# A change to a kernel

A Trainium2 kernel in raw Bass. Each change is traced through the code before it is run; then its result is given, and at the end why.

## The inputs

From the reference program:

~~~python
D_MODEL = 1024
BATCH = 1
SEQ = 512
DEPTH = 1
CHUNK = 64
S5_WIDTH = 512
S5_GROUP = 16
S5_GROUPS = S5_WIDTH // S5_GROUP
S5_STATE = 64
DT_MIN = 1e-3
DT_MAX = 1e-1
MLA_HEADS = 8
QK_NOPE = 64
QK_ROPE = 32
V_HEAD = 64
Q_LORA = 384
KV_LORA = 256
ROPE_THETA = 10000.0
Q_BLOCK = 128
SGU_WIDTH = 512
SGU_GROUPS = 4
SGU_CHUNK = 128
N_BRANCH = 3
BRANCH_WIDTH = 512
FF_HIDDEN = -(-8 * D_MODEL // (3 * 256)) * 256
DEEPNORM_ALPHA = (2 * DEPTH) ** 0.25
DEEPNORM_BETA = (8 * DEPTH) ** -0.25
LN_EPS = 1e-5
RMS_EPS = 1e-6
NEG_INF = -1e30
IN_WIDTHS = (S5_WIDTH, Q_LORA, KV_LORA, QK_ROPE, SGU_WIDTH, SGU_WIDTH, N_BRANCH * D_MODEL)
IN_OFFSETS = tuple(int(o) for o in np.cumsum(IN_WIDTHS)[:-1])
IN_WIDTH = sum(IN_WIDTHS)
_first_inputs = first_inputs
_narrow_inputs = first_inputs
DEPTH_2 = 2
N_MIXERS = 2
N_ATTN_LAYERS = (DEPTH_2 + 1) // 2
N_MLSTM_LAYERS = DEPTH_2 // 2
DIL_CONFIGS = ((128, 1), (512, 4), (2048, 16))
N_GROUPS = len(DIL_CONFIGS)
ATTN_HEADS = 8
def setup_inputs(seed=0):
    out = dict(first_inputs(seed))
    for name, value in second_inputs(seed + 1).items():
        if name != "x":
            out[name + "_2"] = value
    return out
def setup_inputs(seed=0):
    import zlib
    import numpy as np
    out = dict(_drawn_inputs(seed))
    spreads = {}
    factors = {'s5_b_glu': 8.0,
     'attn_norm_2': 8.0,
     'attn_w_in_2': 8.0,
     'attn_w_out_2': 8.0,
     'mlstm_norm_2': 64.0,
     'mlstm_w_in_2': 64.0,
     'mlstm_conv_w_2': 200.0,
     'mlstm_conv_b_2': 200.0,
     'mlstm_ig_bias_2': 200.0,
     'mlstm_fg_bias_2': 200.0,
     'mlstm_head_gain_2': 200.0,
     'mlstm_w_out_2': 64.0,
     'ffn_norm_2': 8.0,
     'ffn_w_in_2': 8.0,
     'ffn_w_out_2': 8.0}
    for name, (base, spread) in spreads.items():
        noise = np.random.default_rng([zlib.crc32(name.encode()), seed]).standard_normal(out[name].shape)
        drawn = base * np.exp(spread * noise) if base else spread * noise
        out[name] = jnp.asarray(drawn.astype(out[name].dtype))
    for name, factor in factors.items():
        out[name] = (out[name] * factor).astype(out[name].dtype)
    return out
~~~

## The kernel

This version passes the check below. Parts that the changes do not touch are left out, as marked.

~~~python
from contextlib import ExitStack
import numpy as np
import concourse.bass as bass
from concourse import mybir
F32 = mybir.dt.float32
F32R = mybir.dt.float32r
I32 = mybir.dt.int32
ALU = mybir.AluOpType
ACT = mybir.ActivationFunctionType
AX = mybir.AxisListType
P = 128
SEQ = 512
TB = SEQ // P
D = 1024
KD = D // P
FF = 2816
FFH = FF // P // 2
# ... lines 18 to 28 left out
RUNS = [("w_proj", 8, 18), ("w_mla_v", 8, 1), ("w_mla_head", 5, 8), ("w_merge_a", 12, 16), ("w_glu", 8, 2),
        ("w_merge_b", 12, 8),
        ("w_mix_out", 8, 8),
        ("w_ff0_in_a", 8, 22), ("w_ff0_out_a", 11, 8), ("w_ff0_in_b", 8, 22), ("w_ff0_out_b", 11, 8),
        ("w_att", 0, 64), ("w_att_out", 8, 8),
# ... lines 34 to 41 left out
COLS = {}
_c = 0
for _name, _n in [("b_ada", 48), ("b_proj", 14), ("b_gate", 24), ("b_glu", 4), ("s5_d", 4), ("q_norm", 3),
# ... lines 45 to 47 left out
    COLS[_name] = _c
    _c += _n
N_COLS = _c
SWAP16 = [(i + 16) % 32 for i in range(32)]
RES = {"mix": 0, "ff0": 1, "att": 3, "ff1": 4, "ml": 6, "ff2": 7}
SQ = {"ln0": 0, "ln1": 1, "att": 2, "ff1": 3, "ml": 4, "ff2": 5, "final": 6}
H_SPLIT = {"mix": 8, "ff0": 16, "att": 24, "ff1": 32, "ml": 40, "head": 48, "ff2": 56}
# ... lines 55 to 62 left out
def pick(a, i):
    if isinstance(i, int):
        return a[:, i, :]
    return a[:, bass.ds(i, 1), :].rearrange("p a b -> p (a b)")
def col(a, i):
    return a[:, i:i + 1] if isinstance(i, int) else a[:, bass.ds(i, 1)]
def two_blocks(nc, t, out):
    ctx = ExitStack()
    with ctx:
        def sb(name, shape, dt=F32):
            return ctx.enter_context(nc.sbuf_tensor(name, shape, dt))
        def bank(name, n=1):
# ... lines 75 to 79 left out
        S = Sems()
# ... lines 81 to 86 left out
        cols = sb("cols", [P, N_COLS])
        ada = sb("ada", [P, 48])
# ... lines 89 to 125 left out
        rot_sum = at(52, "rot_sum", [P, P])
        v_h = rstd[:].rearrange("p (b n) -> p b n", b=TB)
        m_p = [at(52.5 + 2 * i, f"m_p{i}", [P, SEQ]) for i in range(2)]
# ... lines 129 to 152 left out
        merged = [at(16 * i, f"merged{i}", [P, KD, SEQ], F32R) for i in range(2)]
        sig = [at(92 + 2 * i, f"sig{i}", [P, SEQ]) for i in range(2)]
        partial = [at((48, 76)[i], f"partial{i}", [P, 4, SEQ]) for i in range(2)]
        u_hi = at(0, "u_hi", [P, FFH, SEQ], F32R)
        u_lo = at(22, "u_lo", [P, FFH, SEQ], F32R)
        ff_s = at(44, "ff_s", [P, SEQ])
        o_hi = at(0, "o_hi", [P, KD, SEQ], F32R)
        o_lo = at(16, "o_lo", [P, KD, SEQ], F32R)
# ... lines 161 to 194 left out
        gg = bank("gg", 2)
# ... lines 196 to 199 left out
        be = bank("be")
        bf = bank("bf")
        v_banks = [g[0], g[1], be[:], bf[:]]
# ... lines 203 to 206 left out
        def wait(eng, name, value):
            if isinstance(value, int):
                if value > 0:
                    eng.wait_ge(S[name], value)
            else:
                eng.wait_ge(S[name], value)
                if eng is not nc.tensor and eng is not nc.sync:
                    eng.nop(nofuse=True)
# ... lines 215 to 220 left out
        def _(sp):
            def load(name, size, index, u, slot):
                wait(sp, "units_split", u - N_RAW + 1)
                src = t[name][index] if isinstance(index, int) else t[name][bass.ds(index, 1)].rearrange("a p n -> p (a n)")
                sp.dma_start(raw[slot][:, 0:size * P], src).then_inc(S[f"raw_landed{slot}"], 16)
            def load_ada(n, slot, slots=2):
                wait(sp, "ada_used", n + (1 - slots))
                src = t["w_ada"][n] if isinstance(n, int) else t["w_ada"][bass.ds(n, 1)].rearrange("a p k n -> p (a k) n")
# ... lines 229 to 259 left out
        def _(pool):
# ... lines 261 to 279 left out
            def s5_and_merge():
# ... lines 281 to 304 left out
                def chunk(it, last=False):
                    for j in range(4):
# ... lines 307 to 310 left out
                        if not (last and j == 3) and not (isinstance(n, int) and n == 0):
# ... lines 312 to 340 left out
        def _(pe):
            def cols_mm(dst, slot, kb, xs, k0=0, used=True, split_after=None, between=None):
                for k in range(kb):
                    if split_after is not None:
                        pe.wait_ge(S["h_split"], split_after + k + 1)
                    if between is not None:
                        between(k)
                    blk = slice((k0 + k) * P, (k0 + k + 1) * P)
                    pe.matmul(dst, w_hi[slot][:, blk], xs[0][:, k, :], start=k == 0, stop=False)
                    pe.matmul(dst, w_hi[slot][:, blk], xs[1][:, k, :], start=False, stop=False)
                    mm = pe.matmul(dst, w_lo[slot][:, blk], xs[0][:, k, :], start=False, stop=k == kb - 1)
                if used:
                    mm.then_inc(S["units_used"], 1)
                return mm
            def rows_mm(slot, ks, width, xs, first, last, nat=nat):
                for j, k in enumerate(ks):
                    blk = slice(j * width, (j + 1) * width)
                    for b in range(TB):
# ... lines 359 to 362 left out
                        mm = pe.matmul(dst, xs[0][:, k, tok], w_lo[slot][:, blk], start=False,
                                       stop=last and j == len(ks) - 1)
                mm.then_inc(S["units_used"], 1)
            def ready(u):
                pe.wait_ge(S["units_split"], u + 1)
            def token_sums(name):
                for b in range(TB):
                    mm = pe.matmul(be[:, b:b + 1], tb[:, b * P:(b + 1) * P], ones[:, 0:1], start=True, stop=True)
                mm.then_inc(S[name], 1)
            def sum_squares(nth):
                pe.wait_ge(S["sq_added"], nth * 8 + 8)
                token_sums("sq_summed")
            def sum_tokens(nth):
                pe.wait_ge(S["x_summed"], nth)
                token_sums("ln_sum")
            def token_rows(nth):
                pe.wait_ge(S["colv_ready"], nth)
                for b in range(TB):
                    mm = pe.matmul(bf[:, b * P:(b + 1) * P], colv[:, b:b + 1].to_broadcast([P, P]), ident[:],
                                   start=True, stop=True)
                mm.then_inc(S["rows_ready"], 1)
            def residual(name, kb, xs, nth, **first):
                u0 = FIRST[name]
                def pair(i):
                    for s in range(2):
                        ready(i * 2 + (u0 + s))
                        wait(pe, "res_added", i * 2 + (nth * 8 + s - 1))
                        cols_mm(g[(u0 + s) % 2], (u0 + s) % 2, kb, xs, **(first if isinstance(i, int) and s == 0 else {}))
                peeled(pe, 4, pair)
            def feed_forward(n):
# ... lines 393 to 402 stand in the diff
                        cols_mm(g[u0 % 2], u0 % 2, 8, (h_hi, h_lo),
# ... lines 404 to 413 stand in the diff
            for n in range(16):
                mm = pe.matmul(be[:, n:n + 1], ada_sum[:, n * P:(n + 1) * P], ones[:, 0:1], start=True, stop=True)
            mm.then_inc(S["ada_mm"], 1)
            def proj_pair(i):
                for s in range(2):
                    ready(i * 2 + s)
                    wait(pe, "proj_out", i * 2 + (s - 1))
                    cols_mm(g[s], s, 8, (h_hi, h_lo), split_after=0 if isinstance(i, int) and s == 0 else None)
            peeled(pe, 7, proj_pair)
            for n, (dst, src) in enumerate(((bf, ta), (be, tb))):
                pe.wait_ge(S["mla_sq"], n + 1)
                if n == 1:
                    pe.wait_ge(S["ada_1"], 1)
                pe.matmul(dst[:], ones[:], src[:], start=True, stop=True).then_inc(S["mla_sum"], 1)
# ... lines 428 to 441 stand in the diff
            for q in range(4):
                for n in range(TB):
                    mm = pe.matmul(nat[q][:, n * P:(n + 1) * P], vnat[:, n, q * P:(q + 1) * P], sgu_w[:, q, :],
                                   start=True, stop=True)
                mm.then_inc(S["sgu_mm"], 1)
            ready(18)
            pe.wait_ge(S["ckv_split"], 1)
            pe.wait_ge(S["kpe_read"], 1)
            pe.wait_ge(S["ada_2"], 1)
            rows_mm(0, (0, 1), 512, ckvn, True, True, nat=v_banks)
            pe.wait_ge(S["cq_split"], 1)
            pe.wait_ge(S["v_mla_out"], 1)
            pe.wait_ge(S["sgu_out"], 4)
            def mla_in(h, p):
                ready(h + FIRST["w_mla_head"])
                wait(pe, "mla_q_out", h)
                wait(pe, "mla_k_out", h)
                slot = (FIRST["w_mla_head"] + p) % 2
                cols_mm(g[0], slot, 3, cqn, 0, used=False)
                cols_mm(g[1], slot, 2, ckvn, 3)
            def mla_pair(i, last=False):
                def scores(b, p):
                    e, n = i * 8 + (2 * b + p), (b + 1) * P
                    if b == 0:
                        pe.wait_ge(S["mla_q_out"], i * 2 + (p + 1))
                        pe.wait_ge(S["mla_k_out"], i * 2 + (p + 1))
                    wait(pe, "mla_scored", e - 1)
                    pe.matmul([ba, bb][p][:, 0:n], q_t[p][:, b * P:n], k_t[p][:, 0:n], start=True, stop=True)\
                      .then_inc(S["mla_scores"], 1)
                def turn(b, p):
# ... lines 472 to 474 left out
                    for k in range(b + 1):
                        mm = pe.transpose([bc, bd][p][:, k * P:(k + 1) * P], m_p[p][:, k * P:(k + 1) * P], ident[:])
                    mm.then_inc(S["mla_turned"], 1)
                def values(b, p):
# ... lines 479 to 483 left out
                    for k in range(b + 1):
                        mm = pe.matmul(be[64 * p:64 * p + 64, b * P:(b + 1) * P], v_h[:, k, 64 * p:64 * p + 64],
                                       m_pt[p][:, k * P:(k + 1) * P], start=k == 0, stop=k == b)
                    mm.then_inc(S["mla_values"], 1)
# ... lines 488 to 508 left out
                    pe.wait_ge(S["s5_b_staged"], c + 1)
                rows = slice(32 * j, 32 * j + 32)
                wait(pe, "s5_turned", n)
                pe.matmul(ba, s5_bs[rows, 0, :], s5_us[rows, :], start=True, stop=True)
                pe.matmul(bb, s5_bs[rows, 1, :], s5_us[rows, :], start=True, stop=True).then_inc(S["s5_bu"], 1)
            def s5_outputs(n, j, c):
                rows = slice(32 * j, 32 * j + 32)
                if j == 0:
                    pe.wait_ge(S["s5_c_staged"], c + 1)
                    wait(pe, "s5_y_read", c)
                pe.wait_ge(S["s5_hr"], n + 1)
                pe.matmul(bc[rows, :], s5_cs[:, 0, j, :], s5_hr[:], start=True, stop=False)
                pe.wait_ge(S["s5_hi"], n + 1)
                pe.matmul(bc[rows, :], s5_cs[:, 1, j, :], s5_hi[:], start=False, stop=True).then_inc(S["s5_y"], 1)
            def s5_chunk(it, last=False):
                for j in range(4):
                    n = it * 4 + j
                    slot = (FIRST["w_merge_a"] + j) % 2
                    if not (isinstance(n, int) and n == 0):
                        s5_outputs(n - 1, (j - 1) % 4, it if j else it - 1)
                    ready(n + FIRST["w_merge_a"])
                    wait(pe, "gate_sig", n - 1)
                    cols_mm(g[j % 2], slot, 8, (h_hi, h_lo), 0, used=False)
                    if not (last and j == 3):
                        s5_inputs(n + 1, (j + 1) % 4, it if j < 3 else it + 1)
                    wait(pe, "gate_mul", n - 1)
                    cols_mm([be[:], bf[:]][j % 2], slot, 4, (y_mla, y_sgu)[j % 2], 8)
            pe.wait_ge(S["mla_o"], 4)
            s5_inputs(0, 0, 0)
            s5_chunk(0)
            with pe.Fori(1, 3) as it:
# ... lines 540 to 546 stand in the diff
                    ready(u)
# ... lines 548 to 554 stand in the diff
            pe.wait_ge(S["glu_out"], 4)
            u0 = FIRST["w_merge_b"]
            def merge_two(i):
                for s in range(2):
                    ready(i * 2 + (u0 + s))
                    wait(pe, "gate_sig", i * 2 + (15 + s))
                    wait(pe, "gate_mul", i * 2 + (15 + s))
                    cols_mm(g[s], (u0 + s) % 2, 8, (h_hi, h_lo), 0, used=False)
# ... lines 563 to 570 stand in the diff
                sum_squares(SQ[f"ln{nth}"])
                token_rows(2 + 2 * nth)
            layer_norm(0)
            feed_forward(0)
            sum_tokens(2)
            layer_norm(1)
            sum_squares(SQ["att"])
            token_rows(5)
            def project(h, s):
                u0 = FIRST["w_att"]
                ready(h * 8 + (u0 + s))
                wait(pe, "att_copied", h * 6 + (s - 1))
                cols_mm(g[s % 2], (u0 + s) % 2, 8, (h_hi, h_lo),
                        split_after=H_SPLIT["att"] - 8 if isinstance(h, int) and h + s == 0 else None)
            def project_values(h):
                u0 = FIRST["w_att"]
                wait(pe, "att_scored", h * 4)
                wait(pe, "att_pt", h * 4)
                for s in range(2):
                    ready(h * 8 + (u0 + 6 + s))
                    rows_mm((u0 + 6 + s) % 2, range(4 * s, 4 * s + 4), 384, (h_hi, h_lo), s == 0, s == 1)
            def scores(a, p, r):
                if r == 0:
                    pe.wait_ge(S["att_roped"], a * 6 + 6)
                    pe.wait_ge(S["att_v_out"], a + 1)
                wait(pe, "att_scored", a * 4 + r)
                tok = slice(r * P, (r + 1) * P)
                pe.matmul(ba, qk[p][:, 0, tok], qk[p][:, 1, :], start=True, stop=True)
                pe.matmul(bb[:, 0:P], qk[p][:, 2, tok], qk[p][:, 3, tok], start=True, stop=True)
                pe.matmul(bb[:, P:2 * P], qk[p][:, 4, tok], qk[p][:, 5, tok], start=True, stop=True)\
                  .then_inc(S["att_scores"], 1)
            def turn(a, r):
                pe.wait_ge(S["att_norm"], a * 4 + (r + 1))
                wait(pe, "att_pt", a * 4 + r)
                for k in range(6):
                    mm = pe.transpose(bcd[:, k * P:(k + 1) * P], a_p[r % 2][:, k * P:(k + 1) * P], ident[:])
                mm.then_inc(S["att_turned"], 1)
            def values(a, p, r):
                pe.wait_ge(S["att_pt"], a * 4 + (r + 1))
                if r == 0:
                    wait(pe, "att_o", a)
                for k in range(6):
                    v = v_a[p][:, k, 0:P] if k < 4 else v_a[p][:, r, (k - 3) * P:(k - 2) * P]
                    mm = pe.matmul(be[:, r * P:(r + 1) * P], v, a_pt[r % 2][:, k * P:(k + 1) * P], start=k == 0, stop=k == 5)
                mm.then_inc(S["att_values"], 1)
            def att_step(a, p, s):
                if 1 < s < 6:
                    values(a, p, s - 2)
                if s < 4:
                    scores(a, p, s)
                if 0 < s < 5:
                    turn(a, s - 1)
            def att_two(i):
                for p in range(2):
                    h = i * 2 + p
                    for s in range(6):
                        project(h, s)
                        if not (isinstance(h, int) and h == 0):
                            att_step(h - 1, 1 - p, s)
                    project_values(h)
# ... lines 631 to 638 stand in the diff
            sum_squares(SQ["ml"])
            token_rows(7)
            u0 = FIRST["w_ml"]
            ready(u0)
            pe.wait_ge(S["res_added"], RES["ff1"] * 8 + 16)
            cols_mm(g[u0 % 2], u0 % 2, 8, (h_hi, h_lo), split_after=H_SPLIT["ml"] - 8)
            def conv_pair(i):
                for s in range(2):
                    ready(i * 2 + (u0 + 1 + s))
                    wait(pe, "conv_in", i * 2 + (s - 1))
                    if isinstance(i, int) and s == 1:
                        pe.wait_ge(S["gates_read"], 1)
                    cols_mm(g[(u0 + 1 + s) % 2], (u0 + 1 + s) % 2, 8, (h_hi, h_lo))
            peeled(pe, 4, conv_pair)
            for half in range(2):
                for q in range(4):
                    u = u0 + 9 + 4 * half + q
                    ready(u)
                    if half and q == 0:
                        pe.wait_ge(S["ml_v_out"], 1)
                    rows_mm(u % 2, (2 * q, 2 * q + 1), 512, (h_hi, h_lo), q == 0, q == 3)
            pe.wait_ge(S["g_rows"], 1)
            for n in range(10):
                mm = pe.transpose(bf[:, 8 * n:8 * n + 8], g_c[:, n, :], ident[0:8, 0:8])
            mm.then_inc(S["g_cols"], 1)
            pe.wait_ge(S["ml_v_out"], 2)
            uo = u0 + 17
            def square_sums(n, slot):
                pe.wait_ge(S["head_squared"], n + 1)
                for b in range(TB):
                    mm = pe.matmul(col(g[1], n * TB + b), sq[slot][:, b * P:(b + 1) * P], ones[:, 0:1], start=True, stop=True)
                mm.then_inc(S["head_summed"], 1)
            def ml_two(it):
                pe.wait_ge(S["ml_staged"], it + 1)
                for p in range(2):
# ... lines 674 to 679 left out
                    for j in range(4):
                        if j == 2:
                            ready(h + uo)
                            wait(pe, "og_copied", h)
                            cols_mm(g[0], (uo + p) % 2, 8, (h_hi, h_lo))
# ... lines 685 to 687 left out
                    if not (isinstance(h, int) and h == 0):
                        square_sums(h - 1, 1 - p)
                    if p == 0 and isinstance(it, int):
# ... lines 691 to 693 left out
                    for j in range(4):
# ... lines 695 to 697 left out
                        pe.matmul(be[:, j * P:SEQ], v_st[:, j, p * P:(p + 1) * P], sm_t[:, s0:s0 + w], start=j == 0, stop=j == 3)
                        mm = pe.matmul(bf[:, j * P:SEQ], ones[:], sm_t[:, s0:s0 + w], start=j == 0, stop=j == 3)
                    mm.then_inc(S["ml_num"], 1)
            peeled(pe, 4, ml_two)
            square_sums(7, 1)
            spread = [ba, bb, bc, bd, be[:], bf[:]]
            def head_rows(n):
                for b in range(TB):
                    r = ml_r[:, n * TB + b:n * TB + b + 1]
                    mm = pe.matmul(spread[n % 6][:, b * P:(b + 1) * P], r.to_broadcast([P, P]), ident[:], start=True, stop=True)
                mm.then_inc(S["head_rows"], 1)
# ... lines 709 to 714 left out
            residual("w_ml_out", 8, (h_hi, h_lo), RES["ml"], split_after=H_SPLIT["head"] - 8, between=last_rows)
# ... lines 716 to 721 left out
        def _(act):
# ... lines 723 to 734 left out
            for dst, name in ((cols[:], "cols"), (ident[:], "ident")):
# ... lines 736 to 741 left out
            def proj_pair(i):
                for s in range(2):
                    wait(act, "units_used", i * 2 + (s + 1))
                    act.activation(pick(proj, i * 2 + s), g[s], ACT.Identity,
                                   bias=col(cols, i * 2 + (COLS["b_proj"] + s))).then_inc(S["proj_out"], 1)
            peeled(act, 7, proj_pair)
            wait(act, "fills", 1)
            for n, (src, width) in enumerate(((bf, 384), (be, 256))):
# ... lines 750 to 756 left out
            for dst, name in ((cs_mla, "cs_mla"), (rot_sum, "rot_sum"), (mla_mask, "mla_mask")):
# ... lines 758 to 764 left out
            wait(act, "kpe_mm", 1)
# ... lines 766 to 784 left out
            def mla_pair(i):
# ... lines 786 to 790 left out
                act.activation(v_h, v_mla[:, :, slice(i * P, i * P + P) if isinstance(i, int) else bass.ds(i * P, P)], ACT.Copy)\
                   .then_inc(S["mla_v_out"], 1)
                def expo(b, p):
                    e, n = i * 8 + (2 * b + p), (b + 1) * P
                    wait(act, "mla_scored", e + 1)
                    act.activation(m_p[p][:, 0:n], m_p[p][:, 0:n], ACT.Exp, scale=-1.0, bias=m_st[:, 0, 2 * b + p:2 * b + p + 1],
# ... lines 797 to 817 left out
            def k_col(r, n):
                return s5_k[:, r, n:n + 1] if isinstance(n, int) else s5_k[:, r, bass.ds(n, 1)]
            def part(a, n):
                return slice(a, a + n) if isinstance(a, int) else bass.ds(a, n)
# ... lines 822 to 854 left out
            def gate_bias(it, j):
                return col(cols, it * 6 + (COLS["b_gate"] + 3 * (j // 2) + 1 + j % 2))
# ... lines 857 to 869 left out
            def s5_chunk(it, last=False):
                for j in range(4):
                    n = it * 4 + j
                    first, final = isinstance(n, int) and n == 0, last and j == 3
                    if not first:
                        gate(n - 1, (j - 1) % 4, gate_bias(it, j - 1) if j else
                             col(cols, it * 6 + (COLS["b_gate"] - 6 + 5)))
# ... lines 877 to 880 left out
                    if j == 1 and not (isinstance(it, int) and it == 0):
# ... lines 882 to 893 left out
            for n in range(4):
# ... lines 895 to 900 left out
                act.activation(sq[n % 2][:], g[n % 2], ACT.Sigmoid, bias=col(cols, COLS["b_glu"] + n)).then_inc(S["glu_sig"], 1)
            def merge_two(i):
                for s in range(2):
                    wait(act, "units_used", i * 2 + (FIRST["w_merge_b"] + s + 1))
                    wait(act, "gate_mul", i * 2 + (15 + s))
                    act.activation(sq[s][:], g[s], ACT.Sigmoid, bias=col(cols, i * 6 + (COLS["b_gate"] + 3 * s)))\
# ... lines 907 to 914 left out
            def deviation(nth, eps):
                wait(act, "sq_summed", nth + 1)
                act.activation(colv[:], be[:, 0:TB], ACT.Sqrt, scale=1.0 / D, bias=eps[:]).then_inc(S["std"], 1)
            def feed_forward(n):
                for half, ab in enumerate("ab"):
                    u0 = FIRST[f"w_ff{n}_in_{ab}"]
                    j0 = (n * 2 + half) * FFH
                    def one(i):
                        wait(act, "units_used", i * 2 + (u0 + 1))
                        wait(act, "ff_mul", i + j0)
                        act.activation(ff_s[:], g[u0 % 2], ACT.Silu).then_inc(S["ff_silu"], 1)
                    peeled(act, FFH, one)
# ... lines 927 to 939 left out
            for k in range(KD):
                wait(act, "x_normed", k + 1)
                act.activation(x[:, k, :], (rstd, ta)[k % 2][:], ACT.Identity, scale=col(cols, COLS["ln2_g"] + k),
                               bias=col(cols, COLS["ln2_b"] + k))
                act.drain()
                wait(act, "sq_added", SQ["att"] * 8 + k - 1)
                act.activation(sq[k % 2][:], x[:, k, :], ACT.Square).then_inc(S["sq_ready"], 1)
            deviation(SQ["att"], eps_rms)
            high_parts(H_SPLIT["att"] - 8, by_residue)
# ... lines 949 to 975 left out
            def att_two(i):
                for p in range(2):
                    h = i * 2 + p
                    for s in range(6):
                        copy_projection(h, p, s)
                        if not (isinstance(h, int) and h == 0):
# ... lines 982 to 986 left out
            squares(SQ["ff1"], "res_added", RES["att"] * 8 + 1, 1)
# ... lines 988 to 990 left out
            squares(SQ["ml"], "res_added", RES["ff1"] * 8 + 9, 1)
# ... lines 992 to 998 left out
            act.activation(g_ig[:], gb[0:8, :], ACT.Identity, bias=cols[0:8, COLS["ig_b"]:COLS["ig_b"] + 1])
# ... lines 1000 to 1005 left out
            def conv_pair(i):
                for s in range(2):
# ... lines 1008 to 1012 left out
                    act.activation(pick(ml_qk, n), ta[:], ACT.Silu, bias=col(cols, i * 2 + (COLS["conv_b"] + s)))\
# ... lines 1014 to 1016 left out
            for half in range(2):
                wait(act, "units_used", u0 + 13 + 4 * half)
                for b in range(TB):
                    act.activation(ml_v[:, b, 512 * half:512 * half + 512], nat[b], ACT.Copy)
# ... lines 1021 to 1028 left out
            def ml_two(it):
                wait(act, "ml_num", it * 2)
                ds = (lambda a, n: slice(a, a + n)) if isinstance(it, int) else bass.ds
# ... lines 1032 to 1037 left out
                for p in range(2):
# ... lines 1039 to 1051 left out
                    if not (isinstance(h, int) and h == 0):
# ... lines 1053 to 1065 left out
            squares(SQ["ff2"], "res_added", RES["ml"] * 8 + 1, 1)
# ... lines 1067 to 1069 left out
            squares(SQ["final"], "res_added", RES["ff2"] * 8 + 9, 1)
# ... lines 1071 to 1075 left out
        def _(v):
# ... lines 1077 to 1080 left out
            def c1(name, k=0):
                return cols[:, COLS[name] + k:COLS[name] + k + 1]
# ... lines 1083 to 1088 left out
            def ada_chunk(n, s, landed):
                wait(v, f"ada_landed{s}", landed)
                dst = ada_sum[:, n * ADA_COLS:(n + 1) * ADA_COLS] if isinstance(n, int) else ada_sum[:, bass.ds((n - 8) * ADA_COLS, ADA_COLS)]
# ... lines 1092 to 1098 left out
            wait(v, "ada_mm", 1)
            v.tensor_tensor(ada[:, 0:16], be[:, 0:16], cols[:, COLS["b_ada"]:COLS["b_ada"] + 16], ALU.add)
            v.drain()
            v.tensor_scalar(ada[:, 8:16], ada[:, 8:16], 1.0, None, ALU.add).then_inc(S["ada_1"], 1)
# ... lines 1103 to 1117 left out
            def modulated(shift, scale, after):
                split_input(lambda k, dst: v.tensor_scalar(dst, x[:, k, :], ada[:, scale + k:scale + k + 1],
                                                           ada[:, shift + k:shift + k + 1], ALU.mult, ALU.add), after)
# ... lines 1121 to 1125 left out
            ada_chunks(4, 8)
            wait(v, "proj_out", 5)
            for k0, k1, dst in ((0, 3, ta), (3, 5, tb)):
                v.tensor_tensor(dst[:], proj[:, k0, :], proj[:, k0, :], ALU.mult)
                v.drain()
                for k in range(k0 + 1, k1):
                    v.tensor_tensor(rstd[:], proj[:, k, :], proj[:, k, :], ALU.mult)
                    v.drain()
                    v.tensor_tensor(dst[:], dst[:], rstd[:], ALU.add)
                    v.drain()
                v.drain().then_inc(S["mla_sq"], 1)
            ada_chunks(8, 12)
            for n, (k0, k1, dst, name) in enumerate(((0, 3, cqn, "q_norm"), (3, 5, ckvn, "kv_norm"))):
                wait(v, "mla_std", n + 1)
                v.reciprocal(sq[n][:], sq[n][:])
                v.drain()
                for k in range(k0, k1):
                    v.scalar_tensor_tensor(rstd[:], proj[:, k, :], c1(name, k - k0), sq[n][:], ALU.mult, ALU.mult)
                    v.drain()
                    split(dst[0][:, k - k0, :], dst[1][:, k - k0, :], rstd[:])
                    v.drain()
                v.drain().then_inc(S[("cq_split", "ckv_split")[n]], 1)
            wait(v, "sgu_consts", 32)
            wait(v, "units_used", 18)
            for b in range(TB):
                v.tensor_tensor(vnat[:, b, :], nat[b], sgu_rows[:, 0, :], ALU.add)
            v.drain().then_inc(S["vnat_read"], 1)
            v.memset(sgu_w[64:128, :, 0:64], 0.0)
            v.drain().then_inc(S["sgu_wmask"], 1)
            wait(v, "mla_consts", 48)
# ... lines 1156 to 1167 stand in the diff
            v.drain()
            for b in range(TB):
                v.bn_aggr(mv[:, b, :], bst[:, b, :])
            v.drain().then_inc(S["sgu_stats"], 1)
            wait(v, "sgu_std", 1)
            v.reciprocal(sgu_r[:], sgu_r[:])
            v.drain()
            for b in range(TB):
                v.tensor_scalar(vnat[:, b, :], vnat[:, b, :], mv[:, b, 0:1], sgu_r[:, b:b + 1], ALU.subtract, ALU.mult)
                v.drain()
                v.tensor_tensor(vnat[:, b, :], vnat[:, b, :], sgu_rows[:, 1, :], ALU.mult)
# ... lines 1179 to 1184 stand in the diff
                    v.tensor_copy(tb[:], sq[0][:])
                else:
                    v.tensor_tensor(tb[:], tb[:], sq[k % 2][:], ALU.add)
                v.drain().then_inc(S["sq_added"], 1)
            def residual(name, nth, gain, k0, squares=None, sums=False):
                u0 = FIRST[name]
                def tile(k, s):
                    wait(v, "units_used", k + (u0 + 1))
                    v.scalar_tensor_tensor(pick(x, k), g[(u0 + s) % 2], col(gain, k + k0), pick(x, k), ALU.mult, ALU.add)\
                     .then_inc(S["res_added"], 1)
                if squares is None and not sums:
                    def pair(i):
                        for s in range(2):
                            tile(i * 2 + s, s)
                    peeled(v, 4, pair)
                    return
                for k in range(KD):
                    tile(k, k % 2)
                    if squares is not None:
                        if k:
                            add_square(squares, k - 1)
                        continue
                    v.drain()
                    if k == 1:
                        v.tensor_tensor(tb[:], x[:, 0, :], x[:, 1, :], ALU.add)
                    elif k:
                        v.tensor_tensor(tb[:], tb[:], x[:, k, :], ALU.add)
                if squares is not None:
                    add_square(squares, KD - 1)
                else:
                    v.drain().then_inc(S["x_summed"], 1)
            def feed_forward(n, gain, k0, **last):
                for half, ab in enumerate("ab"):
                    u0 = FIRST[f"w_ff{n}_in_{ab}"]
                    j0 = (n * 2 + half) * FFH
                    def one(i):
                        wait(v, "units_used", i * 2 + (u0 + 2))
                        wait(v, "ff_silu", i + (j0 + 1))
                        v.tensor_tensor(ta[:], ff_s[:], g[(u0 + 1) % 2], ALU.mult).then_inc(S["ff_mul"], 1)
                        v.drain()
                        split(pick(u_hi, i), pick(u_lo, i), ta[:])
                        v.drain().then_inc(S["u_split"], 1)
                    peeled(v, FFH, one)
                    residual(f"w_ff{n}_out_{ab}", RES[f"ff{n}"] + half, gain, k0, **(last if half else {}))
# ... lines 1229 to 1237 left out
            def layer_norm(nth, name):
                wait(v, "ln_sum", nth + 1)
                v.tensor_scalar(colv[:], be[:, 0:TB], 1.0 / D, None, ALU.mult)
# ... lines 1241 to 1277 left out
            def mla_pair(i):
# ... lines 1279 to 1282 left out
                def score(b, p):
# ... lines 1284 to 1286 left out
                    v.tensor_tensor_reduce(m_p[p][:, 0:n], [ba, bb][p][:, 0:n], mla_mask[:, SEQ - n:SEQ],
                                           -MLA_SCALE, 3e38, ALU.add, ALU.min, m_st[:, 0, 2 * b + p:2 * b + p + 1])\
                     .then_inc(S["mla_scored"], 1)
                def norm(b, p):
# ... lines 1291 to 1295 left out
                    v.tensor_scalar(m_p[p][:, 0:n], m_p[p][:, 0:n], r, None, ALU.mult).then_inc(S["mla_norm"], 1)
# ... lines 1297 to 1303 left out
                v.tensor_copy(hi, be[:])
                v.drain()
                v.tensor_tensor(lo, be[:], hi, ALU.subtract)
# ... lines 1307 to 1354 left out
            def s5_tile(n, j):
                c_r, c_i, r, i = rstd[:], tb[:], s5_gr[j % 2][:], s5_gi[j % 2][:]
                cs, sn = s5_cos[j % 2][:], s5_sin[j % 2][:]
                mag = (s5_k[:, 3, n:n + 1] if isinstance(n, int) else s5_k[:, 3, bass.ds(n, 1)]).to_broadcast([P, SEQ])
# ... lines 1359 to 1375 left out
                v.tensor_tensor(s5_gc[:], i, cs, ALU.mult)
                v.drain().then_inc(S["s5_g"], 1)
                v.tensor_tensor(c_r, r, cs, ALU.mult)
                v.tensor_tensor(c_i, i, sn, ALU.mult)
                v.drain()
                wait(v, "s5_y", n)
                v.tensor_tensor(s5_hr[:], c_r, c_i, ALU.subtract)
                v.drain().then_inc(S["s5_hr"], 1)
            def gated(n, j, tile):
                wait(v, "gate_sig", n + 1)
                if j % 2 == 0:
                    v.tensor_tensor(tile, sig[0][:], be[:], ALU.mult).then_inc(S["gate_mul"], 1)
                else:
                    v.drain()
                    v.tensor_tensor(rstd[:], sig[1][:], bf[:], ALU.mult).then_inc(S["gate_mul"], 1)
                    v.drain()
                    v.tensor_tensor(tile, tile, rstd[:], ALU.add)
                    v.drain()
            def s5_y(c):
                wait(v, "s5_y", c * 4 + 4)
                u = pick(proj, c + 6)
                v.scalar_tensor_tensor(u, u, col(cols, c + COLS["s5_d"]), bc, ALU.mult, ALU.add)\
                 .then_inc(S["s5_y_read"], 1)
            def s5_chunk(it):
                for j in range(4):
                    n = it * 4 + j
                    s5_tile(n, j)
                    if not (isinstance(n, int) and n == 0):
                        gated(n - 1, (j - 1) % 4, pick(partial[(1, 0, 0, 1)[j]], it - 1 if j == 0 else it))
                        if j == 0:
# ... lines 1406 to 1416 stand in the diff
                v.drain()
                split(y_s5[0][:, n, :], y_s5[1][:, n, :], ta[:])
                v.drain().then_inc(S["glu_out"], 1)
            def merge_two(i):
                for s in range(2):
                    k = i * 2 + s
                    wait(v, "gate_sig", i * 2 + (17 + s))
                    v.tensor_tensor(ta[:], sq[s][:], nat[s], ALU.mult).then_inc(S["gate_mul"], 1)
                    v.drain()
                    tt(ta[:], ta[:], pick(partial[s], i), ALU.add)
                    split(pick(merged[0], k), pick(merged[1], k), ta[:])
                    v.drain().then_inc(S["merged"], 1)
            peeled(v, 4, merge_two)
            residual("w_mix_out", RES["mix"], ada, 16, sums=True)
            layer_norm(0, "ln1")
            gain, shift = (cols[:, COLS[n]:COLS[n] + 8] for n in ("ln1_g", "ln1_b"))
            tt(ln_cols[:, 0, :], gain, ada[:, 32:40], ALU.mult)
            tt(ln_cols[:, 1, :], shift, ada[:, 32:40], ALU.mult)
            tt(ln_cols[:, 1, :], ln_cols[:, 1, :], ada[:, 24:32], ALU.add)
            ts(ln_cols[:, 2, :], gain, ALPHA, None, ALU.mult)
            ts(ln_cols[:, 3, :], shift, ALPHA, None, ALU.mult)
            def norm_and_modulate(k, dst):
                v.tensor_tensor(sq[k % 2][:], x[:, k, :], bf[:], ALU.mult)
                v.drain()
                v.tensor_scalar(dst, sq[k % 2][:], ln_cols[:, 0, k:k + 1], ln_cols[:, 1, k:k + 1], ALU.mult, ALU.add)
            split_input(norm_and_modulate, H_SPLIT["ff0"] - 8)
            feed_forward(0, ada, 40, sums=True)
            layer_norm(1, "ln2")
            for k in range(KD):
                v.tensor_tensor((rstd, ta)[k % 2][:], x[:, k, :], bf[:], ALU.mult)
                v.drain().then_inc(S["x_normed"], 1)
                if k:
                    add_square(SQ["att"], k - 1)
            add_square(SQ["att"], KD - 1)
            rms_split(3, 5, "att_norm", H_SPLIT["att"] - 8, order=by_residue, natural=lambda a: a.rearrange("p (l r) -> p l r", r=4))
# ... lines 1452 to 1454 left out
            ts(a0, a0, cols[0:32, COLS["inv_freq"]:COLS["inv_freq"] + 1], None, ALU.mult)
# ... lines 1456 to 1463 left out
            ts(rope_s[:], rope_s[:], cols[0:32, COLS["rot_sign"]:COLS["rot_sign"] + 1], None, ALU.mult)
# ... lines 1465 to 1485 left out
            def head_out(a):
                wait(v, "att_values", a * 4 + 4)
                hi, lo = (pick(o, a).rearrange("p (l r) -> p l r", r=4) for o in (o_hi, o_lo))
                v.tensor_copy(hi, by_residue(be[:]))
                v.drain()
                v.tensor_tensor(lo, by_residue(be[:]), hi, ALU.subtract)
                v.drain().then_inc(S["att_o"], 1)
            def att_two(i):
                for p in range(2):
                    h = i * 2 + p
                    for s in range(6):
                        if isinstance(h, int) and h == 0:
# ... lines 1498 to 1508 left out
                    if not (isinstance(h, int) and h == 0):
# ... lines 1510 to 1515 left out
            residual("w_att_out", RES["att"], one_col, 0, squares=SQ["ff1"])
# ... lines 1517 to 1522 left out
            ts(g_lf[:], g_lf[:], cols[0:8, COLS["fg_b"]:COLS["fg_b"] + 1], None, ALU.add)
# ... lines 1524 to 1546 left out
            def conv_pair(i):
                for s in range(2):
# ... lines 1549 to 1551 left out
                    tap = lambda k: col(cols, i * 8 + (COLS["conv_w"] + 4 * s + k))
# ... lines 1553 to 1562 left out
            def ml_two(it):
                for p in range(2):
# ... lines 1565 to 1584 left out
                    v.tensor_tensor(pick(ml_h, h), be[:], ta[:], ALU.mult)
# ... lines 1586 to 1591 left out
            def normed(k, dst):
                wait(v, "head_rows", k + 1)
                v.scalar_tensor_tensor(dst, ml_h[:, k, :], c1("head_gain", k), [ba, bb, bc, bd, be[:], bf[:]][k % 6],
# ... lines 1595 to 1598 left out
            residual("w_ml_out", RES["ml"], one_col, 0, squares=SQ["ff2"])
# ... lines 1600 to 1614 left out
def _layout(i):
# ... lines 1616 to 1645 left out
    o["w_mix_out"] = _blocks(i["w_out"][0])
    ffs = [(i["ffn_w_in"][0], i["ffn_w_out"][0])] + [(i["ffn_w_in_2"][n], i["ffn_w_out_2"][n]) for n in (0, 1)]
    for n, (wi, wo) in enumerate(ffs):
        a = _blocks(wi).reshape(2, 2, FFH, P, 1024).transpose(1, 2, 0, 3, 4).reshape(2, 2 * FFH, P, 1024)
        for half, ab in enumerate("ab"):
            o[f"w_ff{n}_in_{ab}"] = a[half]
            o[f"w_ff{n}_out_{ab}"] = _blocks(wo[half * FFH * P:(half + 1) * FFH * P])
# ... lines 1653 to 1655 left out
    o["w_att_out"] = _blocks(i["attn_w_out_2"][0])
# ... lines 1657 to 1662 left out
    def put(name, a):
        c[:, COLS[name]:COLS[name] + a.shape[1]] = a
    put("b_ada", _cols(i["b_ada"][0])); put("b_proj", _cols(bp)); put("b_gate", b_gate)
# ... lines 1666 to 1675 left out
    c[0:32, COLS["inv_freq"]] = cat([freq, freq])
    c[0:16, COLS["rot_sign"]], c[16:32, COLS["rot_sign"]] = -1.0, 1.0
    c[0:8, COLS["ig_b"]], c[0:8, COLS["fg_b"]] = i["mlstm_ig_bias_2"][0], i["mlstm_fg_bias_2"][0]
    o["cols"] = c
# ... lines 1680 to 1690 left out
    o["rot_sum"] = r
# ... lines 1692 to 1740 left out
~~~

## The check

Each version is built for the chip and then run in the instruction-level simulator with its race detector on. The run must end, and the outputs must be finite and agree with the reference within bounds. A version can fail by a data race, a semaphore race, a deadlock, NaN or inf, wrong values, a read of memory that it has not written, or a refusal by the build. The simulator fills memory that was never written with NaN and refuses most reads of bytes that still belong to an earlier tile. The race detector takes semaphore waits and drains, with what follows from them, as order. Queue order serves between TensorE's matmuls and transposes, except in the row-tile case below; on another engine it does not order a compute instruction's write after an earlier compute instruction's read, whatever the distance. It also counts as data races, when nothing orders them, two engines on one PSUM bank and 32-partition quadrant, reads included; two matmuls from different row tiles of one tiling mode into one bank and quadrant; and two Pool instructions in which different Q7 cores both read or both write the same 16 partitions, the cores being counted from each operand's start partition. A wait on an engine's compute instruction covers its earlier compute instructions. Most reads of SBUF or PSUM bytes last written under another tensor's name are refused, padding included.

## Change 1, to the kernel above

~~~diff
--- before.py
+++ after.py
@@ -393,10 +393,8 @@
                 for half, ab in enumerate("ab"):
                     u0 = FIRST[f"w_ff{n}_in_{ab}"]
                     j0 = (n * 2 + half) * FFH
-                    if half == 0:
-                        pe.wait_ge(S["res_added"], RES[f"ff{n}"] * 8)
-                    else:
-                        pe.wait_ge(S["res_added"], (RES[f"ff{n}"] + 1) * 8)
+                    added = (RES[f"ff{n}"] + half) * 8
+                    pe.wait_ge(S["res_added"], added - 1)
                     def gate_up(i):
                         ready(i * 2 + u0)
                         wait(pe, "ff_silu", i + j0)
@@ -404,10 +402,15 @@
                                 split_after=H_SPLIT[f"ff{n}"] - 8 if half == 0 and isinstance(i, int) else None)
                         ready(i * 2 + (u0 + 1))
                         wait(pe, "ff_mul", i + j0)
+                        if isinstance(i, int):
+                            pe.wait_ge(S["res_added"], added)
                         cols_mm(g[(u0 + 1) % 2], (u0 + 1) % 2, 8, (h_hi, h_lo))
                     peeled(pe, FFH, gate_up)
-                    pe.wait_ge(S["u_split"], j0 + FFH)
-                    residual(f"w_ff{n}_out_{ab}", FFH, (u_hi, u_lo), RES[f"ff{n}"] + half)
+                    pe.wait_ge(S["ff_silu"], j0 + FFH)
+                    def hidden(k):
+                        if k in (0, FFH - 1):
+                            pe.wait_ge(S["u_split"], j0 + FFH - (k == 0))
+                    residual(f"w_ff{n}_out_{ab}", FFH, (u_hi, u_lo), RES[f"ff{n}"] + half, between=hidden)
             pe.wait_ge(S["consts"], CONSTS * 16)
             pe.wait_ge(S["fills"], 1)
             pe.wait_ge(S["ada_used"], 8)
@@ -428,14 +431,14 @@
             for u in range(4):
                 ready(14 + u)
                 rows_mm(u % 2, (2 * u, 2 * u + 1), 512, (h_hi, h_lo), u == 0, u == 3)
+            pe.wait_ge(S["kpe_cs"], 1)
+            pe.matmul(g[0], rot_sum[:], m_p[0][:], start=True, stop=True).then_inc(S["kpe_mm"], 1)
             pe.wait_ge(S["ada_used"], 24)
             pe.wait_ge(S["ada_1"], 1)
             pe.wait_ge(S["mla_std"], 2)
             for n in range(16, 48):
                 mm = pe.matmul(be[:, n:n + 1], ada_sum[:, (n - 16) * P:(n - 15) * P], ones[:, 0:1], start=True, stop=True)
             mm.then_inc(S["ada_mm"], 1)
-            pe.wait_ge(S["kpe_cs"], 1)
-            pe.matmul(g[0], rot_sum[:], m_p[0][:], start=True, stop=True).then_inc(S["kpe_mm"], 1)
             pe.wait_ge(S["vnat_done"], 1)
             pe.wait_ge(S["sgu_wmask"], 1)
             pe.wait_ge(S["vnat_read"], 1)
@@ -540,7 +543,6 @@
                 s5_chunk(it)
             s5_chunk(3, last=True)
             s5_outputs(15, 3, 3)
-            pe.wait_ge(S["z_split"], 4)
             for n in range(4):
                 u = FIRST["w_glu"] + n // 2
                 if n % 2 == 0:
@@ -548,7 +550,8 @@
                 if n == 0:
                     pe.wait_ge(S["gate_sig"], 16)
                 wait(pe, "glu_sig", n - 1)
-                mm = cols_mm(g[n % 2], u % 2, 4, z, 4 * (n % 2), used=n % 2 == 1)
+                mm = cols_mm(g[n % 2], u % 2, 4, z, 4 * (n % 2), used=n % 2 == 1,
+                             between=lambda k: pe.wait_ge(S["z_split"], k + 1))
                 if n % 2 == 0:
                     mm.then_inc(S["glu_mm"], 1)
             pe.wait_ge(S["glu_sig"], 4)
@@ -563,8 +566,7 @@
                     cols_mm(nat[s], (u0 + s) % 2, 4, y_s5, 8)
             peeled(pe, 4, merge_two)
             pe.wait_ge(S["gate_sig"], 24)
-            pe.wait_ge(S["merged"], 8)
-            residual("w_mix_out", 8, merged, RES["mix"])
+            residual("w_mix_out", 8, merged, RES["mix"], between=lambda k: pe.wait_ge(S["merged"], k + 1))
             sum_tokens(1)
             def layer_norm(nth):
                 token_rows(1 + 2 * nth)
@@ -631,8 +633,7 @@
             peeled(pe, 4, att_two)
             for s in range(6):
                 att_step(7, 1, s)
-            pe.wait_ge(S["att_o"], 8)
-            residual("w_att_out", 8, (o_hi, o_lo), RES["att"])
+            residual("w_att_out", 8, (o_hi, o_lo), RES["att"], between=lambda k: pe.wait_ge(S["att_o"], k + 1))
             sum_squares(SQ["ff1"])
             token_rows(6)
             feed_forward(1)
@@ -1156,12 +1157,6 @@
             wait(v, "proj_out", 6)
             v.tensor_tensor(m_p[0][:], proj[:, 5, :], cs_mla[:], ALU.mult)
             v.drain().then_inc(S["kpe_cs"], 1)
-            wait(v, "ada_mm", 2)
-            v.tensor_tensor(ada[:, 16:48], be[:, 16:48], cols[:, COLS["b_ada"] + 16:COLS["b_ada"] + 48], ALU.add)
-            v.drain()
-            v.tensor_scalar(ada[:, 16:24], ada[:, 16:24], 1.0, None, ALU.add)
-            v.tensor_scalar(ada[:, 32:48], ada[:, 32:48], 1.0, None, ALU.add)
-            v.drain().then_inc(S["ada_2"], 1)
             wait(v, "vnat_gelu", 1)
             for b in range(TB):
                 v.bn_stats(bst[:, b, :], vnat[:, b, :])
@@ -1179,6 +1174,12 @@
                 v.drain()
                 v.tensor_tensor(vnat[:, b, :], vnat[:, b, :], sgu_rows[:, 2, :], ALU.add)
             v.drain().then_inc(S["vnat_done"], 1)
+            wait(v, "ada_mm", 2)
+            v.tensor_tensor(ada[:, 16:48], be[:, 16:48], cols[:, COLS["b_ada"] + 16:COLS["b_ada"] + 48], ALU.add)
+            v.drain()
+            v.tensor_scalar(ada[:, 16:24], ada[:, 16:24], 1.0, None, ALU.add)
+            v.tensor_scalar(ada[:, 32:48], ada[:, 32:48], 1.0, None, ALU.add)
+            v.drain().then_inc(S["ada_2"], 1)
             def add_square(nth, k):
                 wait(v, "sq_ready", nth * 8 + k + 1)
                 if k == 0:
@@ -1406,11 +1407,13 @@
                             s5_y(it - 1)
             peeled(v, 4, s5_chunk)
             s5_y(3)
-            gated(15, 3, partial[1][:, 3, :])
-            for n in range(4):
+            def split_z(n):
                 wait(v, "s5_gelu", n + 1)
                 split(z[0][:, n, :], z[1][:, n, :], proj[:, 6 + n, :])
                 v.drain().then_inc(S["z_split"], 1)
+            for n in range(4):
+                split_z(n)
+            gated(15, 3, partial[1][:, 3, :])
             for n in range(4):
                 wait(v, "glu_sig", n + 1)
                 v.tensor_tensor(ta[:], proj[:, 6 + n, :], sq[n % 2][:], ALU.mult)
~~~

### Trace

**Step 1. Hunks.**
- a. PE `feed_forward`: the entry wait falls to `added - 1`. `added` is waited before the up product when `i` is an int. The wait on `u_split` becomes one on `ff_silu` plus `hidden(k)`. Banks g[0], g[1]; u_hi, u_lo.
- b. PE: the `kpe_cs` wait and the `rot_sum` matmul into g[0] move ahead of the 32 ada matmuls into `be`.
- c. PE glu: `z_split` 4 becomes `k + 1` per block.
- d. PE mix_out: `merged` 8 becomes `k + 1` per block.
- e. PE att_out: `att_o` 8 becomes `k + 1` per block.
- f. Vector: the `ada_mm` 2 block, ending in `ada_2`, moves behind `vnat_done`.
- g. Vector: the four z splits move ahead of `gated(15, ...)`.

**Step 2. Unit parities for a.** Summing RUNS: w_proj 0, w_mla_v 18, w_mla_head 19, w_merge_a 27, w_glu 43, w_merge_b 45, w_mix_out 53, ff0_in_a 61, ff0_out_a 83, ff0_in_b 91, ff0_out_b 113, w_att 121, w_att_out 185, and the next unit is 193. The starts of mix_out, every ff0 run and att_out are odd. A residual therefore puts even tiles in g[1] and odd tiles in g[0]; a gate goes to g[1] and an up to g[0]. For ff1 this takes its runs to follow from 193 with the same even lengths; its RUNS lines are left out.

**Step 3. Can the gate overwrite an unread tile?** In ff0 half b, `added` = (1+1)*8 = 16, and the entry wait is 15. Tiles 0 to 6 of the half-a residual have been read by then, tile 6 in g[1]. Tile 7, in g[0], may still be being read while the gate writes g[1], another bank. The up product of trip 0 writes g[0] only after `wait_ge(S["res_added"], added)`. In half a, `split_after` also waits for eight h_split, which Vector makes after layer_norm, hence after all eight tiles. For ff1, `added` is 32, matching att's 24 to 32. The body of `peeled` is left out; existing lines such as `split_after=... isinstance(i, int)` already rely on its first trip being an int. Later trips follow on TensorE.

**Step 4. Entering the output residual.** FFH = 2816/128/2 = 11. For j0 = 0, `ff_silu` 11 says that ACT has read every gate from g[1]. Output tile 0 goes to g[1]. Vector may still be reading g[0] for up 10, a different bank. `hidden(0)` waits `u_split` 10, so blocks 0 to 9 are written. Blocks 1 to 9 need no more. `hidden(10)` waits 11 before block 10 is read. Tile 1 then writes g[0], and `u_split` 11 follows the last `ff_mul` on Vector, behind drains. For j0 = 11 the values are 22, 21 and 22; for j0 = 33 they are 44, 43 and 44. `hidden` runs while its own j0 is current, so late binding does no harm. Tile 0 consumes the callback, and `residual` passes it only for `s == 0` with an int `i`, so tile 1 comes after it in queue order.

Could Vector write half b's u while half a's is still read? It waits `units_used` u0+2 of in_b, which PE increments after all of out_a. That order survives.

**Step 5. kpe matmul, hunk b.** g[0] last held projection tile 12. PE itself waited only `proj_out` 12, which covers tiles 0 to 11, and the `mla_std` 2 wait now stands behind the matmul. Is tile 12's read ordered? `kpe_cs` comes from Vector after its loop `wait(v, "mla_std", n + 1)`, n = 0, 1. ACT makes mla_std after `peeled(act, 7, proj_pair)`, and a wait on an engine's compute instruction covers its earlier compute instructions. The chain reaches all 14 copies. The operands hold too: `rot_sum` landed under `mla_consts` 48, three DMAs of 16, and `m_p[0]` is written before the drain that carries kpe_cs.

**Step 6. Does b make a cycle?** Vector needs `units_used` 18 for kpe_cs; PE has issued units 14 to 17 by then. The kpe_cs increment already preceded Vector's ada_mm wait. PE's ada part then needs `ada_used` 24. `ada_chunks(8, 12)` precedes kpe_cs on Vector, and with two slots 12 pairs make 24 chunks, consistent with that count. No printed line before kpe_cs asks for ada_mm 2. ACT's lines around its const loads and after `wait(act, "kpe_mm", 1)` are left out. Whether ACT used kpe_mm as proof that `ada_sum` had been read cannot be seen, and that stays an open risk.

**Step 7. Moved ada_2, hunk f.** PE order: ada matmuls, then `vnat_done`, sgu matmuls into nat, then `ada_2`, then `rows_mm` with v_banks, which includes be and bf. Vector order: vnat_gelu, stats, vnat_done, ada_mm 2, ada_2. PE reaches ada_mm 2 before it asks for vnat_done, so neither side blocks. The bank `be` stays untouched until `wait_ge(S["ada_2"], 1)`. Columns `ada[:, 16:48]` are first used, in printed lines, much later by Vector as the residual gain. ACT's gelu and std lines are left out.

**Step 8. z, hunks c and g.** Previously z_split 4 also proved gated(15) done. What needs that? Glu tile 0 writes g[0] and tile 1 writes g[1]; `gate_sig` 16 is waited at n = 0, so both gates have been read. gated(15) reads sig[1] and bf; glu writes neither bank. In merge, `gate_mul` 15 + s and `glu_out` 4 come first, and Vector makes glu_out after gated(15). Each glu block k waits k + 1, and block 3 waits 4.

Deadlock check: Vector now wants `s5_gelu` 4 before gate_mul 16. It has done gated(14), so gate_mul stands at 15, enough for tile 15's `wait(pe, "gate_mul", n - 1)` = 14. s5_y(3) has given s5_y_read 4. ACT's exact gelu waits are left out; no printed one needs 16. The address of z is left out as well; partial[1] is at 76 to 84 and sig at 92 to 96. An overlap of z with sig[1] would matter now, but nothing printed shows one.

**Step 9. merged, hunk d.** `gate_sig` 24 frees both g banks. Tile 0 of mix_out writes g[1] while Vector may read nat[1], another bank. Block k = 2i + s is written before its `merged` increment, and the callback waits k + 1, ending at 8. Reads and writes fall on different blocks. RES["mix"] = 0, so tile 0's wait of -1 is skipped, which is harmless on a first use.

**Step 10. att_o, hunk e.** `values(7, 1, 0)` already waited att_o 7; block 7 waits 8. Tile 0 writes g[1], whose last content is project(7, 5). The `scores` wait on `att_roped` 48 needs the rotated copies; the copying lines are left out, but roping consumes them. head_out(7) reads `be`, and `be` is next written after `sq_added`, which Vector raises later.

**Step 11. Forecast.** Each removed full wait is replaced by a count that matches its block, and the bank parities fit. The riskiest new access is the hoisted kpe matmul into g[0]; it is closed by `wait(v, "mla_std", n + 1)` ahead of kpe_cs. The remaining doubt lies in unprinted ACT lines and addresses around ada_sum and z. The version is expected to pass.

Verdict before the run: it passes the check (chance of passing: 80 in 100).

### Result

The version passed the check.

## Why change 1 passed

A near version failed with a data race:

~~~text
PsumBankConflict: PSUM bank conflict (core 0): PE WRITE(gg) and the earlier Activation READ(gg) both use PSUM bank 1, partitions 0-31, and nothing orders them: the earlier instruction is Activation instruction #340 and engine PE is only synchronized with Activation instructions through #339.
Prior Instruction I-9430 : ACT Activation out=[dt.float32@ff_s_112_set:[[512, 128], [1, 512]]] in=[dt.float32@gg_set+512:[[1024, 128], [1, 512]], 0, 1, 0] func=ActivationFunctionType.Silu  update:S[ff_silu]++1
[cut]
~~~

From that version to this one:

~~~diff
--- before.py
+++ after.py
@@ -407,4 +407,5 @@
                         cols_mm(g[(u0 + 1) % 2], (u0 + 1) % 2, 8, (h_hi, h_lo))
                     peeled(pe, FFH, gate_up)
+                    pe.wait_ge(S["ff_silu"], j0 + FFH)
                     def hidden(k):
                         if k in (0, FFH - 1):
~~~

The tightest place is the entry of the feed-forward output residual, where the single wait on `u_split` was split over blocks. All ff0 runs start at odd units, so gates and output tile 0 share g[1] while ups use g[0]. The callback `hidden(0)` waits for `u_split` at j0 + 10. Vector's split of trip 9 follows its wait for `ff_silu` j0 + 10, so that count covers the Silu reads of trips 0 to 9 only. The gate of trip 10 is still open. Nothing else that PE waits for before tile 0 covers it: `res_added` concerns earlier tiles, and `u_split` j0 + 11 is asked for only at block 10, after tile 0's first matmul has written g[1].

The line `pe.wait_ge(S["ff_silu"], j0 + FFH)` closes exactly this. The near version lacked it. Its message names a PE write to `gg`, PSUM bank 1, against Activation #340, the Silu read at `gg_set+512`, with PE synchronized only through #339: one Silu short, as the count predicts. The deciding rule is the check's and the PSUM page's: two engines on one bank and quadrant need an order, reads included. The previous full wait on `u_split` gave that order through Vector's wait on `ff_silu`.

On a chip. No chip run of this version is shown, and a pass in the simulator leaves that open.

The trace in hindsight. Step 4 decided it: it read `ff_silu` 11 as covering every gate in g[1], with `u_split` 10 at `hidden(0)` and 11 at `hidden(10)`. Recounted: FFH is 11, ff0_in_a starts at unit 61, out_a at 83, in_b at 91, out_b at 113, so gate and tile 0 both use g[1]. The closing step named the hoisted kpe matmul as riskiest; the near run shows the residual entry also hangs on one line. The pass settles, for the simulator, the doubts about unprinted ACT lines around `ada_sum` and about the address of z, in steps 6 and 8. Steps 2 and 3 assumed the ff1 unit parities and the body of `peeled`; steps 7 and 10 left ACT lines unseen.

To carry over. When a full wait before a matmul group is loosened to per-block counts, check separately that the last read of the destination bank by the other engine is still ordered, since the early count may stop one trip short of it.
